# A change to a kernel

A Trainium2 kernel in raw Bass. Each change is traced through the code before it is run; then its result is given, and at the end why.

## The inputs

From the reference program:

~~~python
D_MODEL = 1024
BATCH = 1
SEQ = 128
DEPTH = 2
DEC_BATCH = 1
DEC_SEQ = 512
PAST_LEN = 128
GRID_W = 64
N_MIXERS = 4
N_DELTA = len(range(0, DEPTH, N_MIXERS))
N_CONV = len(range(1, DEPTH, N_MIXERS))
N_FOURIER = len(range(2, DEPTH, N_MIXERS))
N_POOL = len(range(3, DEPTH, N_MIXERS))
N_DENSE = len(range(0, DEPTH, 2))
N_MOE = len(range(1, DEPTH, 2))
LIN_HEADS = 8
LIN_DK = 128
LIN_DV = 128
LIN_QK = LIN_HEADS * LIN_DK
LIN_V = LIN_HEADS * LIN_DV
CHUNK = 64
SHORT_CONV = 3
FOURIER_GROUPS = 4
POOL_WINDOWS = (2, 4, 8, 16)
POOL_GROUP = D_MODEL // len(POOL_WINDOWS)
D_FF = 2816
N_EXPERTS = 8
TOP_K = 2
D_EXPERT = 1408
NORM_EPS = 1e-6
kernel_name = "hybrid_deltanet_conv_fourier_pool_dit_step"
_drawn_inputs = setup_inputs
def setup_inputs(seed: int = 0) -> dict:
    key = jax.random.key(seed)
    ks = iter(jax.random.split(key, 40))
    f32 = jnp.float32
    D = D_MODEL
    H = LIN_HEADS
    def nrm(shape, scale):
        return jax.random.normal(next(ks), shape, f32) * scale
    dt = jnp.exp(jax.random.uniform(next(ks), (N_DELTA, 2, H), f32, math.log(1e-3), math.log(0.1)))
    dt_bias = dt + jnp.log(-jnp.expm1(-dt))
    a_log = jnp.log(jax.random.uniform(next(ks), (N_DELTA, 2, H), f32, 1.0, 16.0))
    return {
        "x_prompt": nrm((BATCH, SEQ, D), 1.0),
        "x_sample": nrm((DEC_BATCH, DEC_SEQ, D), 1.0),
        "state_fwd": nrm((DEC_BATCH, N_DELTA, H, LIN_DK, LIN_DV), 0.2),
        "state_bwd": nrm((DEC_BATCH, N_DELTA, H, LIN_DK, LIN_DV), 0.2),
        "c": nrm((DEC_BATCH, D), 1.0),
        "c_ctx": nrm((D,), 1.0),
        "norm_w": 1.0 + nrm((DEPTH, 2, D), 0.05),
        "mod_w": nrm((DEPTH, D, 6 * D), 0.5 * D ** -0.5),
        "mod_b": nrm((DEPTH, 6 * D), 0.02),
        "dn_w_in": nrm((N_DELTA, D, 2 * LIN_QK + 2 * LIN_V + 4 * H), D ** -0.5),
        "dn_conv": nrm((N_DELTA, SHORT_CONV, 2 * LIN_QK + LIN_V), SHORT_CONV ** -0.5),
        "dn_a_log": a_log,
        "dn_dt_bias": dt_bias,
        "dn_norm": 1.0 + nrm((N_DELTA, LIN_DV), 0.05),
        "dn_w_out": nrm((N_DELTA, LIN_V, D), LIN_V ** -0.5),
        "sc_w_in": nrm((N_CONV, D, 3 * D), D ** -0.5),
        "sc_conv": nrm((N_CONV, SHORT_CONV, D), SHORT_CONV ** -0.5),
        "sc_w_out": nrm((N_CONV, D, D), D ** -0.5),
        "fn_w_out": nrm((N_FOURIER, D, D), D ** -0.5),
        "pl_w": nrm((N_POOL, len(POOL_WINDOWS), POOL_GROUP, POOL_GROUP), POOL_GROUP ** -0.5),
        "pl_scale": 1.0 + nrm((N_POOL, D), 0.1),
        "ffn_w13": nrm((N_DENSE, D, 2 * D_FF), D ** -0.5),
        "ffn_w2": nrm((N_DENSE, D_FF, D), D_FF ** -0.5),
        "moe_router": nrm((N_MOE, D, N_EXPERTS), D ** -0.5),
        "moe_router_b": nrm((N_MOE, N_EXPERTS), 0.01),
        "moe_w13": nrm((N_MOE, N_EXPERTS, D, 2 * D_EXPERT), D ** -0.5),
        "moe_w2": nrm((N_MOE, N_EXPERTS, D_EXPERT, D), D_EXPERT ** -0.5),
        "final_norm": 1.0 + nrm((D,), 0.05),
    }
def setup_inputs(seed=0):
    import zlib
    import numpy as np
    out = dict(_drawn_inputs(seed))
    spreads = {}
    factors = {'dn_norm': 3.878, 'moe_router_b': 15.88}
    for name, (base, spread) in spreads.items():
        noise = np.random.default_rng([zlib.crc32(name.encode()), seed]).standard_normal(out[name].shape)
        drawn = base * np.exp(spread * noise) if base else spread * noise
        out[name] = __import__('jax').numpy.asarray(drawn.astype(out[name].dtype))
    for name, factor in factors.items():
        out[name] = (out[name] * factor).astype(out[name].dtype)
    return out
~~~

## The kernel

This version passes the check below. Parts that the changes do not touch are left out, as marked.

~~~python
from contextlib import ExitStack
import concourse.bass as bass
from concourse import mybir
F32 = mybir.dt.float32
F32R = mybir.dt.float32r
ALU = mybir.AluOpType
ACT = mybir.ActivationFunctionType
AX = mybir.AxisListType
P = 128
D = 1024
KT = D // P
TC, TS = 128, 512
T = TC + TS
TT = T // P
HALF = T // 2
GRID = 64
CH = 64
H = 8
E = 8
FT = 11
EPS = 1e-6
UNIT = FT * 2 * P
QK_SCALE = float(P) ** -0.5
U_DN_IN, N_DN_IN = 0, 16
U_DN_OUT, N_DN_OUT = 16, 4
U_FFN, N_FFN = 20, 2
U_SC_IN, N_SC_IN = 52, 12
U_SC_OUT, N_SC_OUT = 64, 4
U_MOE = 68
PER_EXPERT = 16
CAP = 192
SLOTS = [(0, 0, P), (1, P, CAP - P)]
MAX_PASS = -(-T // CAP)
MAX_ITEMS = E + 2 * T // CAP
FAR = 4096.0
DOWN_K = [(0, 2), (2, 2), (4, 2), (6, 2), (8, 1), (9, 1), (10, 1)]
M_UNITS = FT + len(DOWN_K)
M_UNIT = KT * 2 * P
N_MOD = 24
N_SLOT = 6
MOD_PER_HEAD = 6
MOD_COL = 400
DOWN = [(0, 0, 2), (1, 2, 2), (2, 4, 2), (3, 6, 1), (4, 7, 1)]
C_NORM, C_FINAL, C_CONV, C_COND = 0, 32, 40, 112
C_MODB, C_SCCONV, C_DNNORM = 0, 96, 120
N_PAR1, N_PAR2 = 128, 121
PER_HEAD = dict(raw=32, s_init=32, conv=15, silu=4, sqr=2, ssum=2, rs=2, qn=1, kn=1, tok_t=2, ktok=1, vtok=1,
                hcol=2, trig=2, grow=2, er=2, dm=10, ex=2, em=2, qe=2, gram=1, qk=1, lt=10, intra=2, ke=2,
                ml=12, x0=2, p=12, pcopy=10, xm=8, xtm=10, xup=10, xtup=12,
                ks0=10, vp0=10, vnm0=10, vn0=10, om0=10, dsm0=10, sup0=10, ocp0=10,
                ks1=10, vp1=10, vnm1=10, vn1=10, om1=10, dsm1=10, sup1=10, ocp1=10,
                sz=1, hsq=2, st_out=32, osq=1, omm=1, oroot=1, ors=1, onrm=1, oready=1)
def build(nc, x_prompt, x_sample, state_fwd, state_bwd, c, c_ctx, norm_w, mod_w, mod_b, dn_w_in, dn_conv,
          dn_a_log, dn_dt_bias, dn_norm, dn_w_out, sc_w_in, sc_conv, sc_w_out, ffn_w13, ffn_w2,
          moe_router, moe_router_b, moe_w13, moe_w2, final_norm, y_prompt, y_sample, new_fwd, new_bwd):
    scratch = nc.dram_tensor("projected", (4 * H, P, T), F32, kind="Internal").ap()
    ctx = ExitStack()
    with ctx:
        def sb(name, shape, dt=F32, stack=ctx):
            return stack.enter_context(nc.sbuf_tensor(name, shape, dt))
        sems = {}
        def sem(name):
            if name not in sems:
                sems[name] = ctx.enter_context(nc.semaphore(name))
            return sems[name]
# ... lines 66 to 88 left out
        g_now = sb("g_now", [P, TT])
        items = sb("items", [P, MAX_ITEMS + 2], mybir.dt.int32)
        slots = sb("slots", [P, CAP])
        small = sb("small", [P, 6, TT * 2 * H])
        weights = ExitStack()
# ... lines 94 to 100 left out
        with ExitStack() as dense:
            a_hi = sb("a_hi", [P, KT, T], F32R, dense)
            a_lo = sb("a_lo", [P, KT, T], F32R, dense)
            with ExitStack() as hid:
                act_hi = sb("act_hi", [P, FT, T], F32R, hid)
# ... lines 106 to 123 left out
            with ExitStack() as rt:
                sb("rt_gap", [P, 2 * FT * T], F32, rt)
                sm = sb("sm", [P, 6, TT, E], F32, rt)
                cmp_gt = sb("cmp_gt", [P, TT, E, E], F32, rt)
                cmp_eq = sb("cmp_eq", [P, TT, E, E], F32, rt)
                before = sb("before", [P, E, E], F32, rt)
# ... lines 130 to 132 left out
                n_of = sb("n_of", [P, 2, E], F32, rt)
                first = sb("first", [P, E + 1], F32, rt)
                nth = sb("nth", [P, MAX_ITEMS + 1, E], F32, rt)
                mine = sb("mine", [P, MAX_ITEMS + 1, E], F32, rt)
                picked = sb("picked", [P, MAX_ITEMS + 1, E], F32, rt)
                item_e = sb("item_e", [P, MAX_ITEMS + 1], F32, rt)
        with ExitStack() as delta:
            oall = sb("oall", [P, H, T], F32, delta)
# ... lines 141 to 150 left out
            ml = sb("ml", [P, 2, TT, P], F32, delta)
            xx = sb("xx", [P, 2, TT, P], F32, delta)
            xt = sb("xt", [P, 2, TT, P], F32, delta)
            pp = sb("pp", [P, 2, TT, P], F32, delta)
            it = sb("it", [P, 2, TT, P], F32, delta)
            qe = sb("qe", [P, 2, T], F32, delta)
            st = sb("st", [P, 2, 2, P], F32, delta)
            vp = sb("vp", [P, 2, P], F32, delta)
            vn = sb("vn", [P, 2, P], F32, delta)
            hcol = sb("hcol", [P, 5, 2, TT], F32, delta)
            hconv = sb("hconv", [P, 3, 3], F32, delta)
        weights.close()
        with ExitStack() as moe:
            m_raw = [sb(f"m_raw{s}", [P, M_UNIT], F32, moe) for s in range(2)]
            m_hi = [sb(f"m_hi{s}", [P, M_UNIT], F32R, moe) for s in range(3)]
            m_lo = [sb(f"m_lo{s}", [P, M_UNIT], F32R, moe) for s in range(3)]
            sb("m_gap", [P, 6 * UNIT - 8 * M_UNIT], F32, moe)
            he_hi = sb("he_hi", [P, KT, CAP], F32R, moe)
            he_lo = sb("he_lo", [P, KT, CAP], F32R, moe)
            hid_hi = sb("hid_hi", [P, FT, CAP], F32R, moe)
            hid_lo = sb("hid_lo", [P, FT, CAP], F32R, moe)
            m_sg = sb("m_sg", [P, CAP], F32, moe)
            m_prod = sb("m_prod", [P, CAP], F32, moe)
            pick = sb("pick", [P, TT, CAP], F32R, moe)
            item_slot = sb("item_slot", [P, TT, MAX_ITEMS + 1], F32, moe)
            item_gate = sb("item_gate", [P, TT, MAX_ITEMS + 1], F32, moe)
            sb("m_gap2", [P, 2 * KT * T - (2 * KT + 2 * FT + 2 + TT) * CAP - 2 * TT * (MAX_ITEMS + 1)], F32, moe)
            ht_hi = sb("ht_hi", [P, TT, D], F32R, moe)
            ht_lo = sb("ht_lo", [P, TT, D], F32R, moe)
            y_hi = sb("y_hi", [P, 2, D], F32R, moe)
            y_lo = sb("y_lo", [P, 2, D], F32R, moe)
            back = sb("back", [P, 2, T], F32R, moe)
            g_slot = sb("g_slot", [P, 2], F32, moe)
        ytok = xtok
        psum = ctx.enter_context(nc.psum_tensor("psum", [P, 8, 512], F32))
        psf = psum[:, :, :].rearrange("p b c -> p (b c)")
        def wide(k):
            return psf[:, 1024 * k:1024 * k + T]
        def tiles(ap):
            return ap.rearrange("p (t c) -> p t c", t=TT)
        def halves(b):
            return psum[:, b:b + 2, 0:HALF]
        def two(ap):
            return ap.rearrange("p (a c) -> p a c", a=2)
        SPANS = [(0, TC, 0), (TC, T, 1)]
        block = ctx.enter_context(nc.Block())
        @block.sync
        def _(sp):
            for dst, src in [
                (par1[C_NORM:C_NORM + 32, :], norm_w.rearrange("l n (k p) -> (l n k) p", p=P)),
                (par1[C_FINAL:C_FINAL + 8, :], final_norm.rearrange("(k p) -> k p", p=P)),
                (par1[C_CONV:C_CONV + 72, :], dn_conv.rearrange("o j (k p) -> (o j k) p", p=P)),
                (par1[C_COND:C_COND + 8, :], c_ctx.rearrange("(k p) -> k p", p=P)),
                (par1[C_COND + 8:C_COND + 16, :], c.rearrange("o (k p) -> (o k) p", p=P)),
                (par2[C_SCCONV:C_SCCONV + 24, :], sc_conv.rearrange("o j (k p) -> (o j k) p", p=P)),
                (par2[C_DNNORM:C_DNNORM + 1, :], dn_norm),
                (par2[C_MODB:C_MODB + 48, :], mod_b[0].rearrange("(k p) -> k p", p=P)),
                (par2[C_MODB + 48:C_MODB + 96, :], mod_b[1].rearrange("(k p) -> k p", p=P)),
# ... lines 209 to 215 left out
            ]:
                sp.dma_start(dst, src).then_inc(sem("params"), 16)
            def load(s, dst_src):
                for dst, src in dst_src:
                    sp.dma_start(dst, src).then_inc(sem(f"loaded{s}"), 16)
            def square_unit(w, u, s):
                dst = raw[s][:, 0:KT * 256].rearrange("p (k m) -> p k m", k=KT)
                src = w.rearrange("(k p) m -> p k m", p=P)[:, :, bass.ds(u * 256, 256)]
                load(s, [(dst[:, 0:4, :], src[:, 0:4, :]), (dst[:, 4:8, :], src[:, 4:8, :])])
            def gated_unit(w, j, s, up):
                dst = raw[s][:, 0:KT * 256].rearrange("p (k g m) -> p k g m", k=KT, g=2)
                src = w.rearrange("(k p) m -> p k m", p=P)
                load(s, [(dst[:, :, 0, :], src[:, :, bass.ds(j * P, P)]),
                         (dst[:, :, 1, :], src[:, :, bass.ds(j * P + up, P)])])
            def down_unit(w, row0, m0, nm, s):
                dst = raw[s][:, 0:FT * nm * P].rearrange("p (k m) -> p k m", k=FT)
                src = w[bass.ds(row0, FT * P), m0 * P:(m0 + nm) * P].rearrange("(k p) m -> p k m", p=P)
                load(s, [(dst[:, 0:6, :], src[:, 0:6, :]), (dst[:, 6:FT, :], src[:, 6:FT, :])])
            def pairs(n, fn, free, base, before):
                for s in range(2):
                    if before is not None:
                        sp.wait_ge(sem(before[0]), before[1] - 1 + s)
                    fn(0, s)
                if n > 1:
                    with sp.Fori(1, n) as i:
                        for s in range(2):
                            sp.wait_ge(sem(free), i * 2 + (base + s - 1))
                            fn(i, s)
            def expert_units(u0, w13, w2, j0, row0, up):
                with sp.Fori(0, 5) as i:
                    for s in range(2):
                        sp.wait_ge(sem("split"), i * 2 + u0 + (s - 1))
                        gated_unit(w13, i * 2 + s + j0, s, up)
                sp.wait_ge(sem("split"), u0 + 9)
                gated_unit(w13, j0 + 10, 0, up)
                for n, m0, nm in DOWN:
                    sp.wait_ge(sem("split"), u0 + 10 + n)
                    down_unit(w2, row0, m0, nm, (11 + n) % 2)
            def mod_unit(i, s):
                dst = m_slot[s][:, 0:KT * 256].rearrange("p (k m) -> p k m", k=KT)
                src = mod_w[0].rearrange("(k p) m -> p k m", p=P)[:, :, bass.ds(i * (N_SLOT * 256) + s * 256, 256)]
                sp.dma_start(dst, src).then_inc(sem(f"mod_in{s}"), 16)
            for s in range(N_SLOT):
                mod_unit(0, s)
# ... lines 260 to 282 left out
            def m_load(j, turn, dst_src):
                sp.wait_ge(sem(f"m_split{j % 2}"), turn + (j // 2 + 1))
                for dst, src in dst_src:
                    sp.dma_start(dst, src).then_inc(sem(f"m_loaded{j % 2}"), 16)
            sp.wait_ge(sem("items"), 1)
            n_items = sp.value_load(items[0:1, MAX_ITEMS + 1:MAX_ITEMS + 2], min_val=1, max_val=MAX_ITEMS)
            def m_gated(x, tiles_):
                e = sp.value_load(items[0:1, bass.ds(x, 1)], min_val=0, max_val=E - 1)
                turn = x * (M_UNITS // 2)
                src13 = w13_all[bass.ds(e * D, D), :].rearrange("(k p) m -> p k m", p=P)
                for j in tiles_:
                    dst = m_raw[j % 2][:, :].rearrange("p (k g m) -> p k g m", k=KT, g=2)
                    m_load(j, turn, [(dst[:, :, g, :], src13[:, :, (g * FT + j) * P:(g * FT + j + 1) * P])
                                     for g in range(2)])
                return e, turn
# ... lines 298 to 310 left out
        def head_wait(eng, name, h, k):
            eng.wait_ge(sem(name), h * PER_HEAD[name] + k)
        def m_cols(j):
            return M_UNIT if j < FT else DOWN_K[j - FT][1] * D
        def m_low(eng, x, j):
            n, q = m_cols(j), j % 3
            eng.wait_ge(sem("m_high"), x * M_UNITS + (j + 1))
            eng.tensor_tensor(m_lo[q][:, 0:n], m_raw[j % 2][:, 0:n], m_hi[q][:, 0:n].bitcast(F32), ALU.subtract)\
            .then_inc(sem(f"m_split{j % 2}"), 1)
        @block.gpsimd
        def _(pool):
            steps = [0]
            def step(ins):
                steps[0] += 1
                ins.then_inc(sem("mask"), 1)
                pool.wait_ge(sem("mask"), steps[0])
# ... lines 327 to 347 left out
            pool.memset(eps[:, :], EPS).then_inc(sem("masks"), 1)
            def split(u, s, cols, loaded, first=False):
                pool.wait_ge(sem(f"loaded{s}"), loaded)
                if not first:
                    pool.wait_ge(sem("multiplied"), u - 1)
                pool.tensor_tensor(w_hi[s][:, 0:cols], raw[s][:, 0:cols], zero[:, :].broadcast_to([P, cols]), ALU.add)\
                    .then_inc(sem("hi"), 1)
                pool.wait_ge(sem("hi"), u + 1)
                pool.tensor_tensor(w_lo[s][:, 0:cols], raw[s][:, 0:cols], w_hi[s][:, 0:cols].bitcast(F32),
                                   ALU.subtract).then_inc(sem("split"), 1)
            def loads(u, s, offset):
                return (u - s + (offset + 2)) * 16
            def pairs(n, u0, offset):
                with pool.Fori(0, n) as i:
                    for s in range(2):
                        u = i * 2 + (u0 + s)
                        split(u, s, KT * 256, loads(u, s, offset))
            def expert_units(u0, offset):
                with pool.Fori(0, 5) as i:
                    for s in range(2):
                        u = i * 2 + u0 + s
                        split(u, s, KT * 256, loads(u, s, offset))
                split(u0 + 10, 0, KT * 256, loads(u0 + 10, 0, offset))
                for n, m0, nm in DOWN:
                    s = (11 + n) % 2
                    split(u0 + 11 + n, s, FT * nm * P, loads(u0 + 11 + n, s, offset))
            def head_products():
                with pool.Fori(0, H) as h:
                    W = lambda name, k: head_wait(pool, name, h, k)
                    def masked(l):
                        for d in range(2):
                            if l == 1:
                                W("xtup", d + 1)
                            W("p", 2 * l - 1 + d)
                            pool.tensor_tensor(ml[:, d, :, :], lt[:, d, :, :],
                                               level[:, l, :].unsqueeze(1).broadcast_to([P, TT, P]), ALU.mult)\
                                .then_inc(sem("ml"), 1)
# ... lines 385 to 415 left out
        def order(d):
            cc = [(0, 0, 0), (0, 0, 1)]
            ss = [(1, 1 + i // 2, i % 2) for i in range(TS // CH)]
            return cc + ss if d == 0 else cc[::-1] + ss[::-1]
        @block.tensor
        def _(pe):
            def wide_mm(k, lhsT, rhs, name):
                pe.matmul(wide(k)[:, 0:512], lhsT, rhs[:, 0:512], start=True, stop=True)
                pe.matmul(wide(k)[:, 512:T], lhsT, rhs[:, 512:T], start=True, stop=True).then_inc(sem(name), 1)
            def tile_mm(k, lhs, rhs, name):
                for t in range(TT):
                    mm = pe.matmul(wide(k)[:, t * P:(t + 1) * P], lhs(t), rhs(t), start=True, stop=True)
                mm.then_inc(sem(name), 1)
            def unit(u, s, kts, nm, mov_hi, mov_lo, first=False):
                pe.wait_ge(sem("split"), u + 1)
                if not first:
# ... lines 432 to 442 left out
            def square_units(n, u0, mov_hi, mov_lo):
                start = 0
                if u0 == 0:
                    for s in range(2):
                        unit(s, s, KT, 2, mov_hi, mov_lo, first=True)
                    start = 1
                if n > start:
                    with pe.Fori(start, n) as i:
                        for s in range(2):
                            unit(i * 2 + (u0 + s), s, KT, 2, mov_hi, mov_lo)
            def modulation():
                pe.wait_ge(sem("cond"), 2)
                with pe.Fori(0, N_MOD // N_SLOT) as i:
                    for s in range(N_SLOT):
                        pe.wait_ge(sem(f"mod_in{s}"), i * 16 + 16)
                        w = m_slot[s][:, 0:KT * 256].rearrange("p (k m) -> p k m", k=KT)
                        for m in range(2):
                            for k in range(KT):
                                mm = pe.matmul(psum[:, 0, bass.ds(i * (4 * N_SLOT) + (4 * s + 2 * m), 2)],
                                               w[:, k, m * P:(m + 1) * P], cond[:, k, :],
                                               start=(k == 0), stop=(k == KT - 1))
                        mm.then_inc(sem("mod_used"), 1)
            def next_modulation(h, tiles_):
                for i in tiles_:
                    pe.wait_ge(sem(f"loaded{i % 2}"),
                               h * (8 * MOD_PER_HEAD) + 16 * (N_DN_IN + i // 2 + 1))
                    w = raw[i % 2][:, 0:KT * P].rearrange("p (k m) -> p k m", k=KT)
                    for k in range(KT):
                        mm = pe.matmul(psum[:, 7, bass.ds(h * (2 * MOD_PER_HEAD) + (MOD_COL + 2 * i), 2)],
                                       w[:, k, :], cond[:, k, :], start=(k == 0), stop=(k == KT - 1))
                    mm.then_inc(sem("mod_used"), 1)
            def norm(q):
                pe.wait_ge(sem("sq_added"), (KT - 1) * (q + 1))
                for a in range(2):
                    mm = pe.matmul(psum[:, a, 0:HALF], ones[:, :], rstd[:, a * HALF:(a + 1) * HALF],
                                   start=True, stop=True)
                mm.then_inc(sem("norm_sum"), 1)
            def output_sum(h):
                head_wait(pe, "osq", h, 1)
                wide_mm(2, ones[:, :], ot[:, 1, :], "omm")
            def head(h, before):
                W = lambda name, k: head_wait(pe, name, h, k)
# ... lines 485 to 533 left out
                for j in range(10):
                    for d in range(2):
                        kind, t, hh = order(d)[j]
                        R = slice(CH * hh, CH * hh + CH)
# ... lines 538 to 556 left out
                    for d in range(2):
                        kind, t, hh = order(d)[j]
                        R = slice(CH * hh, CH * hh + CH)
# ... lines 560 to 564 left out
                    for d in range(2):
                        kind, t, hh = order(d)[j]
                        R = slice(CH * hh, CH * hh + CH)
# ... lines 568 to 576 left out
            def expert(u0, hidden):
                with pe.Fori(0, 5) as i:
                    for s in range(2):
                        unit(i * 2 + u0 + s, s, KT, 2, a_hi, a_lo)
                unit(u0 + 10, 0, KT, 2, a_hi, a_lo)
                for n, m0, nm in DOWN:
                    if n == 0:
                        pe.wait_ge(sem("act_lo"), hidden + (FT + 1))
                    unit(u0 + 11 + n, (11 + n) % 2, FT, nm, act_hi, act_lo)
            def gather(x):
                pe.wait_ge(sem("picked"), x + 1)
                for b in range(4):
                    for k in (2 * b, 2 * b + 1):
                        for n, src in enumerate((ht_hi, ht_lo)):
                            for t in range(TT):
                                mm = pe.matmul(psum[:, b, (k % 2) * CAP:(k % 2 + 1) * CAP],
                                               src[:, t, k * P:(k + 1) * P], pick[:, t, :],
                                               start=(n == 0 and t == 0), stop=(n == 1 and t == TT - 1))
                    mm.then_inc(sem("gathered"), 1)
            def turn_back(x):
                for i, s0, ns in SLOTS:
                    for t in range(TT):
                        pe.transpose(wide(2 + i)[0:ns, t * P:(t + 1) * P], pick[:, t, s0:s0 + ns].bitcast(F32), ident)
                for i, s0, ns in SLOTS:
                    for t in range(TT):
                        mm = pe.matmul(psum[0:ns, 2 * i + 5, 256:257], pick[:, t, s0:s0 + ns].bitcast(F32),
                                       g_now[:, t:t + 1], start=(t == 0), stop=(t == TT - 1))
                mm.then_inc(sem("turned"), 1)
            def scatter(x):
                pe.wait_ge(sem("y_split"), x * 2 + 2)
                for m in range(KT):
                    if m >= 2:
                        pe.wait_ge(sem("added"), x * KT + (m + 1))
                    for n, (i, s0, ns) in enumerate(SLOTS):
                        for v, src in enumerate((y_hi, y_lo)):
                            for c0, c1 in ((0, 512), (512, T)):
                                mm = pe.matmul(wide(2 + m % 2)[:, c0:c1], src[0:ns, i, m * P:(m + 1) * P],
                                               back[0:ns, i, c0:c1], start=(n == 0 and v == 0), stop=(n == 1 and v == 1))
                    mm.then_inc(sem("scattered"), 1)
            def routed(x):
                for j in range(M_UNITS):
# ... lines 618 to 626 left out
                    if j < FT:
# ... lines 628 to 631 left out
                        for g in range(2):
                            for k in range(KT):
                                c = (2 * k + g) * P
                                for n, (w, v) in enumerate(((wh, he_hi), (wh, he_lo), (wl, he_hi))):
                                    mm = pe.matmul(psum[:, q, g * CAP:(g + 1) * CAP], w[:, c:c + P], v[:, k, :],
                                                   start=(k == 0 and n == 0), stop=(k == KT - 1 and n == 2))
                        mm.then_inc(sem("multiplied"), 1)
                        continue
                    k0, nk = DOWN_K[j - FT]
                    if j == FT:
                        pe.wait_ge(sem("turned_out"), x * 2 + 2)
# ... lines 643 to 646 left out
                    for k in range(nk):
                        for i, s0, ns in SLOTS:
                            for n, (v, w) in enumerate(((hid_hi, wh), (hid_hi, wl), (hid_lo, wh))):
                                for a in range(2):
                                    mm = pe.matmul(psum[0:ns, 4 + 2 * i + a, :], v[:, k0 + k, s0:s0 + ns],
# ... lines 652 to 672 left out
            pe.wait_ge(sem("x_evac"), TT)
            square_units(8, U_DN_IN, a_hi, a_lo)
            pe.wait_ge(sem("wab_lo"), 1)
            pe.wait_ge(sem("evacuated"), N_DN_IN)
            for t in range(TT):
                for k in range(KT):
                    for n, (x_, w_) in enumerate(((a_hi, wab_hi), (a_hi, wab_lo), (a_lo, wab_hi))):
                        mm = pe.matmul(psum[:, 0, t * 32:(t + 1) * 32], x_[:, k, t * P:(t + 1) * P], w_[:, k, :],
                                       start=(k == 0 and n == 0), stop=(k == KT - 1 and n == 2))
            mm.then_inc(sem("ab_mm"), 1)
            pe.wait_ge(sem("g_ready"), 1)
            for d in range(2):
                pe.matmul(psum[:, 2, 40 * d:40 * d + 40], tri[:, d, :],
                          tab[:, 0, d, :, :].rearrange("p h t -> p (h t)"), start=True, stop=True)
            pe.matmul(psum[:, 3, 0:80], same[:, 6, :], tab[:, 0, :, :, :].rearrange("p d h t -> p (d h t)"),
                      start=True, stop=True).then_inc(sem("gc_mm"), 1)
            pe.wait_ge(sem("tab"), 3)
            head(0, False)
            with pe.Fori(1, H) as h:
                head(h, True)
            output_sum(H - 1)
            pe.wait_ge(sem("act_lo"), 1)
            square_units(2, U_DN_OUT, act_hi, act_lo)
            norm(1)
            pe.wait_ge(sem("h_lo"), 2 * KT)
            with pe.Fori(0, N_FFN) as e:
                expert(e * PER_EXPERT + U_FFN, e * FT)
            pe.wait_ge(sem("evacuated"), U_SC_IN)
            norm(2)
            pe.wait_ge(sem("h_lo"), 3 * KT)
            square_units(6, U_SC_IN, a_hi, a_lo)
            pe.wait_ge(sem("cy_split"), 2)
            square_units(2, U_SC_OUT, a_hi, a_lo)
            norm(3)
            pe.wait_ge(sem("h_lo"), 4 * KT)
            for n, src in enumerate((a_hi, a_lo)):
                for t in range(TT):
                    i = n * TT + t
                    if i >= 2:
                        pe.wait_ge(sem("ht"), i - 1)
                    for k in range(KT):
                        mm = pe.transpose(psum[:, 4 + 2 * (i % 2) + k // 4, (k % 4) * P:(k % 4 + 1) * P],
                                          src[:, k, t * P:(t + 1) * P].bitcast(F32), ident)
                    mm.then_inc(sem("ht_t"), 1)
            pe.wait_ge(sem("wrt_lo"), 1)
            for t in range(TT):
                for k in range(KT):
                    for n, (x_, w_) in enumerate(((a_hi, wrt_hi), (a_hi, wrt_lo), (a_lo, wrt_hi))):
                        mm = pe.matmul(psum[:, 2, t * E:(t + 1) * E], x_[:, k, t * P:(t + 1) * P], w_[:, k, :],
                                       start=(k == 0 and n == 0), stop=(k == KT - 1 and n == 2))
            mm.then_inc(sem("router_mm"), 1)
            pe.wait_ge(sem("sel"), 1)
            pe.matmul(psum[:, 0, 0:TT * E], earlier[:, :], sel[:, :, :].rearrange("p t e -> p (t e)"),
                      start=True, stop=True)
            pe.matmul(psum[:, 1, 0:TT * E], ones[:, :], sel[:, :, :].rearrange("p t e -> p (t e)"),
                      start=True, stop=True).then_inc(sem("counted"), 1)
            pe.wait_ge(sem("items"), 1)
            pe.wait_ge(sem("ht"), 2 * TT)
            n_items = pe.value_load(items[0:1, MAX_ITEMS + 1:MAX_ITEMS + 2], min_val=1, max_val=MAX_ITEMS)
            gather(0)
            with pe.Fori(0, n_items) as x:
                routed(x)
            scatter(n_items)
            norm(4)
            for t in range(TT):
                if t == 0:
                    pe.wait_ge(sem("y_scaled"), 2 * KT)
                if t >= 2:
                    pe.wait_ge(sem("y_evac"), t - 1)
                for k in range(KT):
                    mm = pe.transpose(psum[:, 2 + 2 * (t % 2) + k // 4, (k % 4) * P:(k % 4 + 1) * P],
                                      yT[:, k, t * P:(t + 1) * P], ident)
                mm.then_inc(sem("y_t"), 1)
        @block.scalar
        def _(act):
            def norm(q, ready, count):
                act.wait_ge(sem(ready), count)
                for k in range(KT):
                    if k >= 2:
                        act.wait_ge(sem("sq_added"), (KT - 1) * q + max(1, k - 2))
                    act.activation(sq[:, k % 2, :], xT[:, k, :], ACT.Square).then_inc(sem("squared"), 1)
                act.wait_ge(sem("norm_sum"), q + 1)
                act.activation(two(ms[:, :]), halves(0), ACT.Sqrt, scale=1.0 / D, bias=eps[:, :])\
                    .then_inc(sem("rms"), 1)
            def norm_hi(q, n):
                for k in range(KT):
                    for i, (c0, c1, w) in enumerate(SPANS):
                        act.wait_ge(sem("h_scaled"), 2 * (KT * q + k) + i + 1)
                        act.activation(a_hi[:, k, c0:c1], hp[:, k % 2, c0:c1], ACT.Identity,
                                       bias=mod[:, 24 * n + k, w:w + 1]).then_inc(sem("h_hi"), 1)
            def evac_stage(u, i, s):
                act.wait_ge(sem("multiplied"), u + 1)
                if i is not None:
                    act.wait_ge(sem(f"stored{s}"), i * 16)
                act.activation(stage[:, s, :, :].rearrange("p m (a c) -> p (m a) c", a=2),
                               psum[:, 4 * s:4 * s + 4, 0:HALF], ACT.Copy).then_inc(sem("evacuated"), 1)
                act.wait_ge(sem("evacuated"), u + 1)
                act.dma_start(scratch.rearrange("(u m) p t -> u p m t", m=2)[bass.ds(u, 1)]
                              .rearrange("o p m t -> p (o m) t"), stage[:, s, :, :]).then_inc(sem(f"stored{s}"), 16)
            def fetch(h):
                act.dma_start(praw[:, :, :], scratch.rearrange("(g h) p t -> h p g t", g=4)[bass.ds(h, 1)]
                              .rearrange("o p g t -> p (o g) t")).then_inc(sem("raw"), 32)
            def output_square(h):
                act.activation(ot[:, 1, :], ot[:, 0, :], ACT.Square).then_inc(sem("osq"), 1)
            def output_root(h):
                head_wait(act, "omm", h, 1)
                act.activation(ot[:, 1, :], wide(2), ACT.Sqrt, scale=1.0 / P, bias=eps[:, :])\
                    .then_inc(sem("oroot"), 1)
            def head(h, before, more):
                W = lambda name, k: head_wait(act, name, h, k)
                act.wait_ge(sem("head"), h + 1)
                if before:
                    output_square(h - 1)
                for d, src in enumerate((state_fwd, state_bwd)):
                    act.dma_start(st[:, 1, d, :], src[0, 0, bass.ds(h, 1)].rearrange("o k v -> (o k) v"))\
                        .then_inc(sem("s_init"), 16)
                for n, i in enumerate((1, 0)):
                    W("conv", 5 * (n + 1))
                    act.activation(cv[:, i, :], cv[:, i, :], ACT.Silu).then_inc(sem("silu"), 1)
# ... lines 792 to 795 left out
                act.activation(cv[:, 2, :], cv[:, 2, :], ACT.Silu).then_inc(sem("silu"), 1)
                for n, dst in enumerate((er[:, 1, :], qe[:, 0, :])):
                    W("ssum", n + 1)
                    act.activation(dst, wide(1 - n), ACT.Sqrt, bias=eps[:, :]).then_inc(sem("hsq"), 1)
                if before:
                    output_root(h - 1)
                for d in (1, 0):
                    W("grow", 2 - d)
                    W("dm", 10 - 5 * d)
                    W("kn", 1)
                    act.activation(ee[:, d, :, :], ee[:, d, :, :], ACT.Exp).then_inc(sem("ex"), 1)
                for d in (1, 0):
                    act.activation(er[:, d, :], wide(d), ACT.Exp).then_inc(sem("er"), 1)
                W("tok_t", 1)
                act.activation(vtok[:, :, :], tiles(wide(3)), ACT.Copy).then_inc(sem("vtok"), 1)
# ... lines 811 to 824 left out
                for j in range(10):
                    for d in range(2):
                        kind, t, hh = order(d)[j]
                        R = slice(CH * hh, CH * hh + CH)
# ... lines 829 to 833 left out
                    for d in range(2):
# ... lines 835 to 837 left out
                        act.activation(ot[:, d, cols], psum[:, 4 * d + 2, 0:CH], ACT.Copy).then_inc(sem(f"ocp{d}"), 1)
                for d, dst in enumerate((new_fwd, new_bwd)):
                    W(f"sup{d}", 2)
                    act.dma_start(dst[0, 0, bass.ds(h, 1)].rearrange("o k v -> (o k) v"), st[:, 0, d, :])\
                        .then_inc(sem("st_out"), 16)
            def gate_unit(u, s, j):
                act.wait_ge(sem("multiplied"), u + 1)
                act.wait_ge(sem("evacuated"), u)
                act.activation(two(sg[:, :]), halves(4 * s), ACT.Silu).then_inc(sem("silu_g"), 1)
                act.wait_ge(sem("evacuated"), u + 1)
                act.activation(act_hi[:, bass.ds(j, 1), :].rearrange("p o c -> p (o c)"), prod[:, :],
                               ACT.Copy).then_inc(sem("act_hi"), 1)
            def expert(u0):
                with act.Fori(0, 5) as i:
                    for s in range(2):
                        gate_unit(i * 2 + u0 + s, s, i * 2 + s)
                gate_unit(u0 + 10, 0, FT - 1)
# ... lines 855 to 871 left out
            act.wait_ge(sem("negabs"), 1)
            act.activation(small[:, 1, :], small[:, 1, :], ACT.Exp).then_inc(sem("e_negabs"), 1)
            act.wait_ge(sem("e_negabs"), 1)
            act.activation(small[:, 1, :], small[:, 1, :], ACT.Ln, bias=ones[:, 0:1]).then_inc(sem("ln1p"), 1)
            act.activation(alog[:, :], alog[:, :], ACT.Exp).then_inc(sem("ea"), 1)
            act.wait_ge(sem("ab_mm"), 1)
            act.wait_ge(sem("ab_read"), 1)
            act.activation(small[:, 3, :].rearrange("p (t c) -> p t c", t=TT),
                           psum[:, 0, 0:160].rearrange("p (t c) -> p t c", t=TT)[:, :, 16:32], ACT.Exp,
                           scale=-1.0).then_inc(sem("e_b"), 1)
            act.wait_ge(sem("gc"), 1)
            act.activation(small[:, 4, :], small[:, 4, :], ACT.Exp).then_inc(sem("e_gc"), 1)
            act.wait_ge(sem("gdiff"), 1)
            act.activation(tab[:, 4, :, :, :].rearrange("p d h t -> p (d h t)"), small[:, 5, :], ACT.Exp)\
                .then_inc(sem("tab"), 1)
            act.wait_ge(sem("stored0"), 16 * 8)
# ... lines 888 to 892 left out
                head(h, True, True)
            head(H - 1, True, False)
            act.wait_ge(sem("head"), H + 1)
            output_square(H - 1)
            output_root(H - 1)
            act.wait_ge(sem("oready"), H)
            act.activation(act_hi[:, 0:H, :], oall[:, :, :], ACT.Copy).then_inc(sem("o_hi"), 1)
            norm(1, "evacuated", U_FFN)
            norm_hi(1, 1)
            with act.Fori(0, N_FFN) as e:
                expert(e * PER_EXPERT + U_FFN)
            norm(2, "evacuated", U_SC_IN)
            act.wait_ge(sem("alpha"), 4)
            norm_hi(2, 0)
            with act.Fori(0, 2) as i:
                for s in range(2):
                    u = i * 2 + (U_SC_IN + s)
                    act.wait_ge(sem("multiplied"), u + 1)
                    act.activation(cu[:, bass.ds(i * 4 + 2 * s, 2), :].rearrange("p m (a c) -> p (m a) c", a=2),
                                   psum[:, 4 * s:4 * s + 4, 0:HALF], ACT.Copy).then_inc(sem("evacuated"), 1)
            act.wait_ge(sem("evacuated"), U_SC_IN + N_SC_IN)
            act.activation(a_hi[:, :, :], cy[:, :, :], ACT.Copy).then_inc(sem("cy_hi"), 1)
            norm(3, "evacuated", U_MOE)
            norm_hi(3, 1)
            for i in range(2 * TT):
                act.wait_ge(sem("ht_t"), i + 1)
                act.activation((ht_hi if i < TT else ht_lo)[:, i % TT, :], psum[:, 4 + 2 * (i % 2):6 + 2 * (i % 2), :]
                               .rearrange("p b c -> p (b c)"), ACT.Copy).then_inc(sem("ht"), 1)
            act.wait_ge(sem("rt_shift"), 1)
            act.activation(sm[:, 1, :, :], sm[:, 1, :, :], ACT.Exp).then_inc(sem("rt_exp"), 1)
            def gathered(x):
                for b in range(4):
                    act.wait_ge(sem("gathered"), x * 4 + (b + 1))
                    act.activation(he_hi[:, 2 * b:2 * b + 2, :].rearrange("p k c -> p (k c)"), psum[:, b, 0:2 * CAP],
                                   ACT.Copy).then_inc(sem("he_hi"), 1)
            def m_high(x, j):
                n, q = m_cols(j), j % 3
                act.wait_ge(sem(f"m_loaded{j % 2}"), x * (16 * M_UNITS) + 32 * (j // 2 + 1))
                act.wait_ge(sem("multiplied"), x * M_UNITS + (U_MOE + j - 2))
                act.activation(m_hi[q][:, 0:n], m_raw[j % 2][:, 0:n], ACT.Copy).then_inc(sem("m_high"), 1)
            def routed(x):
                for j in range(M_UNITS):
                    if j + 2 < M_UNITS:
                        m_high(x, j + 2)
                    else:
                        m_high(x + 1, j + 2 - M_UNITS)
                    if j == FT - 1:
                        act.wait_ge(sem("turned"), x + 1)
                        for i, s0, ns in SLOTS:
                            act.activation(g_slot[0:ns, i:i + 1], psum[0:ns, 2 * i + 5, 256:257], ACT.Copy)\
                                .then_inc(sem("g_slot"), 1)
                            act.activation(back[0:ns, i, :], wide(2 + i)[0:ns, :], ACT.Copy).then_inc(sem("turned_out"), 1)
                    if j < FT:
                        act.wait_ge(sem("multiplied"), x * M_UNITS + (U_MOE + j + 1))
                        act.wait_ge(sem("m_prod"), x * FT + (j + 1))
                        act.activation(m_sg[:, :], psum[:, j % 3, 0:CAP], ACT.Silu).then_inc(sem("m_silu"), 1)
                        act.wait_ge(sem("m_prod"), x * FT + (j + 2))
                        act.activation(hid_hi[:, j, :], m_prod[:, :], ACT.Copy).then_inc(sem("hid_hi"), 1)
# ... lines 951 to 957 left out
            act.wait_ge(sem("items"), 1)
            n_items = act.value_load(items[0:1, MAX_ITEMS + 1:MAX_ITEMS + 2], min_val=1, max_val=MAX_ITEMS)
            gathered(0)
            m_high(0, 0)
# ... lines 962 to 966 left out
        def _(dve):
            def norm(q, w_of, out=None):
                for k in range(1, KT):
                    dve.wait_ge(sem("squared"), KT * q + k + 1)
                    if k > 1:
                        dve.wait_ge(sem("sq_added"), (KT - 1) * q + k - 1)
                    dve.tensor_tensor(rstd[:, :], sq[:, 0, :] if k == 1 else rstd[:, :], sq[:, k % 2, :], ALU.add)\
                        .then_inc(sem("sq_added"), 1)
                dve.wait_ge(sem("rms"), q + 1)
                dve.reciprocal(rstd[:, :], ms[:, :]).then_inc(sem("rstd"), 1)
                dve.wait_ge(sem("rstd"), q + 1)
                n = q % 2
                def scaled(k):
                    if out is None and k >= 2:
                        dve.wait_ge(sem("h_lo"), KT * q + k - 1)
                    for c0, c1, w in SPANS:
                        dst = hp[:, k % 2, c0:c1] if out is None else out[:, k, c0:c1]
                        dve.scalar_tensor_tensor(out=dst, in0=xT[:, k, c0:c1], scalar=w_of(k, w), in1=rstd[:, c0:c1],
                                                 op0=ALU.mult, op1=ALU.mult)\
                            .then_inc(sem("h_scaled" if out is None else "y_scaled"), 1)
                def rest(k):
                    for i, (c0, c1, w) in enumerate(SPANS):
                        dve.wait_ge(sem("h_hi"), 2 * (KT * q + k) + i + 1)
                        ins = dve.scalar_tensor_tensor(out=a_lo[:, k, c0:c1], in0=hp[:, k % 2, c0:c1],
                                                       scalar=mod[:, 24 * n + k, w:w + 1],
                                                       in1=a_hi[:, k, c0:c1].bitcast(F32),
                                                       op0=ALU.add, op1=ALU.subtract)
                    ins.then_inc(sem("h_lo"), 1)
                scaled(0)
                if out is None:
                    for k in range(KT):
                        if k + 1 < KT:
                            scaled(k + 1)
                        rest(k)
                else:
                    for k in range(1, KT):
                        scaled(k)
# ... lines 1004 to 1018 left out
            def a_of(n):
                return lambda k, w: alpha[:, n, k, w:w + 1]
            PIECES = [(0, 0, TC, 0), (0, TC, HALF - TC, 1), (1, 0, HALF, 1)]
            def residual(u, s, m_of, nm, gmod, last=None):
                dve.wait_ge(sem("multiplied"), u + 1)
                for m in range(nm):
                    for b, c0, n, w in PIECES:
                        xs = xT[:, bass.ds(m_of + m, 1), b * HALF + c0:b * HALF + c0 + n]\
                            .rearrange("p o c -> p (o c)")
                        ins = dve.scalar_tensor_tensor(out=xs, in0=psum[:, 4 * s + 2 * m + b, c0:c0 + n],
                                                       scalar=mod[:, bass.ds(m_of + (gmod + m), 1), w], in1=xs,
                                                       op0=ALU.mult, op1=ALU.add)
                ins.then_inc(sem("evacuated"), 1)
            def out_units(u0, gmod):
                with dve.Fori(0, 2) as i:
                    for s in range(2):
                        residual(i * 2 + (u0 + s), s, i * 4 + 2 * s, 2, gmod)
            def gate_unit(u, s, j, n0):
                dve.wait_ge(sem("silu_g"), n0 + 1)
                dve.wait_ge(sem("act_lo"), n0 + 1)
                dve.tensor_tensor(two(prod[:, :]), two(sg[:, :]), halves(4 * s + 2), ALU.mult)\
                    .then_inc(sem("evacuated"), 1)
                dve.wait_ge(sem("act_hi"), n0 + 1)
                dve.tensor_tensor(act_lo[:, bass.ds(j, 1), :].rearrange("p o c -> p (o c)"), prod[:, :],
                                  act_hi[:, bass.ds(j, 1), :].rearrange("p o c -> p (o c)").bitcast(F32),
                                  ALU.subtract).then_inc(sem("act_lo"), 1)
            def expert(u0, n0):
# ... lines 1046 to 1049 left out
                for n, m0, nm in DOWN:
# ... lines 1051 to 1059 left out
                    ins.then_inc(sem("evacuated"), 1)
            def conv(dst, src, w, tag, n0):
                def lat(ap):
                    return ap[:, TC:T].rearrange("p (r c) -> p r c", c=GRID)
                dve.tensor_scalar(dst, src, w(1), None, ALU.mult).then_inc(sem(tag), 1)
                dve.wait_ge(sem(tag), n0 + 1)
                taps = [(dst[:, 1:TC], src[:, 0:TC - 1], w(0)),
# ... lines 1067 to 1074 left out
            def output_reciprocal(h):
                head_wait(dve, "oroot", h, 1)
                dve.reciprocal(ot[:, 1, :], ot[:, 1, :]).then_inc(sem("ors"), 1)
            def output_norm(h):
                head_wait(dve, "ors", h, 1)
                dve.scalar_tensor_tensor(out=ot[:, 1, :], in0=ot[:, 0, :], scalar=col2[:, C_DNNORM:C_DNNORM + 1],
                                         in1=ot[:, 1, :], op0=ALU.mult, op1=ALU.mult).then_inc(sem("onrm"), 1)
            def output_gate(h):
                head_wait(dve, "onrm", h, 1)
                head_wait(dve, "silu", h, 4)
                dst = oall[:, h, :] if isinstance(h, int) else oall[:, bass.ds(h, 1), :].rearrange("p o c -> p (o c)")
                dve.tensor_tensor(dst, ot[:, 1, :], zs[:, :], ALU.mult).then_inc(sem("oready"), 1)
            def head(h, before):
                W = lambda name, k: head_wait(dve, name, h, k)
# ... lines 1089 to 1107 left out
                def unit_norm(n, i, root, nm, sc):
                    W("hsq", n + 1)
                    dve.reciprocal(root, root).then_inc(sem("rs"), 1)
                    W("rs", n + 1)
                    W("sqr", n + 1)
                    dve.scalar_tensor_tensor(out=cv[:, i, :], in0=cv[:, i, :], scalar=sc, in1=root,
                                             op0=ALU.mult, op1=ALU.mult).then_inc(sem(nm), 1)
# ... lines 1115 to 1162 left out
                for j in range(10):
                    for d in range(2):
                        kind, t, hh = order(d)[j]
                        R = slice(CH * hh, CH * hh + CH)
# ... lines 1167 to 1282 left out
            def step(ins):
                rt[0] += 1
                ins.then_inc(sem("rt"), 1)
                dve.wait_ge(sem("rt"), rt[0])
# ... lines 1287 to 1291 left out
            step(dve.tensor_reduce(red(0).rearrange("p t o -> p (t o)"), lg, AX.X, ALU.max))
            dve.tensor_tensor(sm[:, 1, :, :], lg, wideE(red(0)), ALU.subtract).then_inc(sem("rt_shift"), 1)
            dve.wait_ge(sem("rt_exp"), 1)
            step(dve.tensor_reduce(red(1).rearrange("p t o -> p (t o)"), sm[:, 1, :, :], AX.X, ALU.add))
            step(dve.reciprocal(red(2), red(1)))
# ... lines 1297 to 1336 left out
            NI = MAX_ITEMS + 1
# ... lines 1338 to 1352 left out
            step(dve.tensor_copy(items[:, 0:NI], item_e[:, :]))
            dve.tensor_copy(items[:, NI:NI + 1], first[:, E:E + 1]).then_inc(sem("items"), 1)
            dve.wait_ge(sem("items"), 1)
            dve.wait_ge(sem("ht"), 2 * TT)
# ... lines 1357 to 1362 left out
            def pick_tokens(x):
                for t in range(TT):
                    ins = dve.tensor_scalar(pick[:, t, :], slots[:, :], item_slot[:, t, bass.ds(x, 1)], None,
                                            ALU.is_equal)
                ins.then_inc(sem("picked"), 1)
            def gathered_low(x):
                for b in range(4):
                    dve.wait_ge(sem("he_hi"), x * 4 + (b + 1))
                    dve.tensor_tensor(he_lo[:, 2 * b:2 * b + 2, :].rearrange("p k c -> p (k c)"),
                                      psum[:, b, 0:2 * CAP],
                                      he_hi[:, 2 * b:2 * b + 2, :].rearrange("p k c -> p (k c)").bitcast(F32),
                                      ALU.subtract).then_inc(sem("he_lo"), 1)
            def add_scattered(x):
                for m in range(KT):
                    dve.wait_ge(sem("scattered"), x * KT + (m + 1))
                    for c0, c1, w in SPANS:
                        ins = dve.scalar_tensor_tensor(out=xT[:, m, c0:c1], in0=wide(2 + m % 2)[:, c0:c1],
                                                       scalar=mod[:, 40 + m, w:w + 1], in1=xT[:, m, c0:c1],
                                                       op0=ALU.mult, op1=ALU.add)
                    ins.then_inc(sem("added"), 1)
# ... lines 1383 to 1425 left out
_INS = ['x_prompt', 'x_sample', 'state_fwd', 'state_bwd', 'c', 'c_ctx', 'norm_w', 'mod_w', 'mod_b', 'dn_w_in',
        'dn_conv', 'dn_a_log', 'dn_dt_bias', 'dn_norm', 'dn_w_out', 'sc_w_in', 'sc_conv', 'sc_w_out', 'ffn_w13',
        'ffn_w2', 'moe_router', 'moe_router_b', 'moe_w13', 'moe_w2', 'final_norm']
_OUTS = [((1, 128, 1024), 'float32'), ((1, 512, 1024), 'float32'),
         ((1, 1, 8, 128, 128), 'float32'), ((1, 1, 8, 128, 128), 'float32')]
def kernel(**inputs):
# ... lines 1432 to 1437 left out
    for name in _INS:
        a = _np.ascontiguousarray(inputs[name])
        arrays[f"in_{name}_dram"] = a
        args.append(nc.dram_tensor(f"in_{name}_dram", a.shape, _mybir.dt.from_np(a.dtype), kind="ExternalInput").ap())
    for i, (shape, dtype) in enumerate(_OUTS):
        dt = _mybir.dt.from_np(_np.dtype(dtype))
        args.append(nc.dram_tensor(f"out_{i}_dram", shape, dt, kind="ExternalOutput").ap())
# ... lines 1445 to 1448 left out
~~~

## The check

Each version is built for the chip and then run in the instruction-level simulator with its race detector on. The run must end, and the outputs must be finite and agree with the reference within bounds. A version can fail by a data race, a semaphore race, a deadlock, NaN or inf, wrong values, a read of memory that it has not written, or a refusal by the build. The simulator fills memory that was never written with NaN and refuses most reads of bytes that still belong to an earlier tile.

## Change 1, to the kernel above

~~~diff
--- before.py
+++ after.py
@@ -33,7 +33,7 @@
 MAX_PASS = -(-T // CAP)
 MAX_ITEMS = E + 2 * T // CAP
 FAR = 4096.0
-DOWN_K = [(0, 2), (2, 2), (4, 2), (6, 2), (8, 1), (9, 1), (10, 1)]
+DOWN_K = [(0, 1), (1, 1), (2, 1), (3, 2), (5, 2), (7, 2), (9, 2)]
 M_UNITS = FT + len(DOWN_K)
 M_UNIT = KT * 2 * P
 N_MOD = 24
@@ -172,15 +172,15 @@
             m_sg = sb("m_sg", [P, CAP], F32, moe)
             m_prod = sb("m_prod", [P, CAP], F32, moe)
             pick = sb("pick", [P, TT, CAP], F32R, moe)
-            item_slot = sb("item_slot", [P, TT, MAX_ITEMS + 1], F32, moe)
-            item_gate = sb("item_gate", [P, TT, MAX_ITEMS + 1], F32, moe)
-            sb("m_gap2", [P, 2 * KT * T - (2 * KT + 2 * FT + 2 + TT) * CAP - 2 * TT * (MAX_ITEMS + 1)], F32, moe)
+            sb("m_gap2", [P, 2 * KT * T - (2 * KT + 2 * FT + 2 + TT) * CAP], F32, moe)
             ht_hi = sb("ht_hi", [P, TT, D], F32R, moe)
             ht_lo = sb("ht_lo", [P, TT, D], F32R, moe)
             y_hi = sb("y_hi", [P, 2, D], F32R, moe)
             y_lo = sb("y_lo", [P, 2, D], F32R, moe)
             back = sb("back", [P, 2, T], F32R, moe)
             g_slot = sb("g_slot", [P, 2], F32, moe)
+            item_slot = sb("item_slot", [P, TT, MAX_ITEMS + 1], F32, moe)
+            item_gate = sb("item_gate", [P, TT, MAX_ITEMS + 1], F32, moe)
         ytok = xtok
         psum = ctx.enter_context(nc.psum_tensor("psum", [P, 8, 512], F32))
         psf = psum[:, :, :].rearrange("p b c -> p (b c)")
@@ -705,9 +705,9 @@
             square_units(2, U_SC_OUT, a_hi, a_lo)
             norm(3)
             pe.wait_ge(sem("h_lo"), 4 * KT)
-            for n, src in enumerate((a_hi, a_lo)):
-                for t in range(TT):
-                    i = n * TT + t
+            def tokens_back(first, last):
+                for i in range(first, last):
+                    src, t = (a_hi, a_lo)[i // TT], i % TT
                     if i >= 2:
                         pe.wait_ge(sem("ht"), i - 1)
                     for k in range(KT):
@@ -721,11 +721,13 @@
                         mm = pe.matmul(psum[:, 2, t * E:(t + 1) * E], x_[:, k, t * P:(t + 1) * P], w_[:, k, :],
                                        start=(k == 0 and n == 0), stop=(k == KT - 1 and n == 2))
             mm.then_inc(sem("router_mm"), 1)
+            tokens_back(0, 5)
             pe.wait_ge(sem("sel"), 1)
             pe.matmul(psum[:, 0, 0:TT * E], earlier[:, :], sel[:, :, :].rearrange("p t e -> p (t e)"),
                       start=True, stop=True)
             pe.matmul(psum[:, 1, 0:TT * E], ones[:, :], sel[:, :, :].rearrange("p t e -> p (t e)"),
                       start=True, stop=True).then_inc(sem("counted"), 1)
+            tokens_back(5, 2 * TT)
             pe.wait_ge(sem("items"), 1)
             pe.wait_ge(sem("ht"), 2 * TT)
             n_items = pe.value_load(items[0:1, MAX_ITEMS + 1:MAX_ITEMS + 2], min_val=1, max_val=MAX_ITEMS)
@@ -914,12 +916,12 @@
             act.activation(a_hi[:, :, :], cy[:, :, :], ACT.Copy).then_inc(sem("cy_hi"), 1)
             norm(3, "evacuated", U_MOE)
             norm_hi(3, 1)
+            act.wait_ge(sem("rt_shift"), 1)
+            act.activation(sm[:, 1, :, :], sm[:, 1, :, :], ACT.Exp).then_inc(sem("rt_exp"), 1)
             for i in range(2 * TT):
                 act.wait_ge(sem("ht_t"), i + 1)
                 act.activation((ht_hi if i < TT else ht_lo)[:, i % TT, :], psum[:, 4 + 2 * (i % 2):6 + 2 * (i % 2), :]
                                .rearrange("p b c -> p (b c)"), ACT.Copy).then_inc(sem("ht"), 1)
-            act.wait_ge(sem("rt_shift"), 1)
-            act.activation(sm[:, 1, :, :], sm[:, 1, :, :], ACT.Exp).then_inc(sem("rt_exp"), 1)
             def gathered(x):
                 for b in range(4):
                     act.wait_ge(sem("gathered"), x * 4 + (b + 1))
~~~

### Trace

1. The hunks, in order.
   - `DOWN_K` keeps seven entries and changes the k-tiles per down unit. It touches `m_raw`, `m_hi`, `m_lo` and the tail of `routed`.
   - `item_slot` and `item_gate` move behind `g_slot`, and `m_gap2` grows by their size.
   - On TensorE the transposes become `tokens_back`, called as (0, 5) after the router and (5, 10) after the counting matmuls. Banks 4-7, semaphores `ht_t` and `ht`.
   - On ScalarE the router `Exp` moves ahead of the ten `ht` copies. Semaphores `rt_shift` and `rt_exp`.

2. `DOWN_K`: does it still cover every k-tile? It covers 0, 1, 2, 3-4, 5-6, 7-8, 9-10, so 11 tiles each once. `M_UNITS` stays 11+7=18, so `j % 2` and `j % 3` keep their phase between items. `m_cols` gives 1024 for j=11..13 and 2048 for j=14..17, within `M_UNIT`=2048. `m_high` and `m_low` take the same `m_cols`, so split widths agree. Can the loaded count differ? `32 * (j // 2 + 1)` needs two DMAs per unit for both widths; both widths existed before at other positions. The down load, the waits on hidden tiles and the start/stop flags are in the left-out parts of sync and `routed`. The printed `v[:, k0 + k, ...]` indexes by k0, and first and last units still begin at 0 and end at 10.

3. Space and place of the moved tables. `MAX_ITEMS` = 8+1280//192 = 14, so each table is 5*15=75 floats. `m_gap2` gains 150, so `ht_hi` stays at the end of `a_lo`. From there: `ht_hi`/`ht_lo` 10240, `y_hi`/`y_lo` to 14336, `back` to 15616, `g_slot` to 15618, tables 15618-15768 plus any padding. The two tables take 600 bytes per partition; the total cannot be formed.

4. Which older bytes lie beneath the tables? `rt` begins with `rt_gap` of 14080; `sm` ends at 14320, `cmp_gt` at 14640, `cmp_eq` at 14960, `before` at 15024. Three left-out lines hold U floats. Then `n_of`, `first`, `nth`, `mine`, `picked`, `item_e` add 16+9+360+15=400, ending at 15424+U. An overlap with `item_slot` needs U above 194. Tiles of [P, TT, E] would give 120, but those lines are left out, so this remains a risk rather than a finding. `item_e` is copied to `items` before the table code, and `mine` would be reached only with U above 329.

5. Who writes the tables, and before which read? `pick_tokens` reads `item_slot`; their computation falls in left-out DVE lines. The printed `dve.wait_ge(sem("ht"), 2 * TT)` remains, and in the old layout the tables covered `a_hi`/`a_lo`, which needed exactly that wait. The new place no longer covers operands of the transposes. The name and shapes are unchanged, so every writer still reaches them. Earlier delta tiles may have used the new bytes; the left-out declarations do not show which.

6. Circular waiting? TensorE: router matmuls after `wrt_lo`, `router_mm`, then i=0 and 1 without a wait, i=2 needs `ht`>=1, i=4 needs 3. ScalarE first waits `rt_shift`, which DVE issues after the router's logits and a reduction; the printed part of that chain needs nothing from `ht`. `Exp` then gives `rt_exp`, and copies i=0..4 follow `ht_t` 1..5. `sel` comes from DVE after `rt_exp`. TensorE does the counting, then i=5 needs `ht`>=4, i=9 needs 8; ScalarE has no other wait between. DVE reaches the `ht`>=10 wait only after `items`, which needs `counted`, issued before `tokens_back(5, ...)`. The chain has no cycle.

7. Banks. Can the later transposes collide with the router? Transposes write 4+2*(i%2)+k//4, so 4-5 and 6-7. The router uses bank 2 and the counts banks 0 and 1. DVE reading logits or counts meets no transpose. Reuse: i=2 rewrites banks 4-5 after `ht`>=1, the copy of i=0. The last residual's reads of 4-7 precede norm 3, and TensorE waits `h_lo`>=4*KT. The Trainium skill states that collisions go by bank and quadrant, and these are disjoint. `gather(0)` still follows `items` and `ht`>=10.

8. Does `ht` writing harm live routing tiles? `ht_hi` and `ht_lo` occupy 0-10240, inside `rt_gap`; `sm` starts at 14080. DVE's routing work can run beside the copies. The moved `Exp` reads and writes `sm[:, 1]` after `rt_shift`, and the DVE reduction waits `rt_exp`.

9. Python scope: `mm` is local inside `tokens_back`, so `router_mm` is attached to the outer router matmul, and the transposes raise `ht_t` on their own last instruction. `first` shadows only within the function. Both halves sum to i=0..9, `src` being `a_hi` for 0-4.

10. Weighing: no printed line gives a fault. The riskiest access is the write of `item_slot` at its new address, ordered after the transposes by `dve.wait_ge(sem("ht"), 2 * TT)` but overlapping routing tiles if the three unseen ones are large. The forecast is a pass, with wrong values from that overlap as the main alternative.

Verdict before the run: it passes the check (chance of passing: 79 in 100).

### Result

The version passed the check.

## Why change 1 passed

A near version failed with a data race:

~~~text
RaceCondition: Single-core race (core 0)
WRITE(item_gate) without proper synchronization with prior op READ(a_lo) which is PE instruction #9997, but this WRITE is only synchronized with PE instructions through #9967.
Prior Instruction I-4921 :  PE Matmult out=[dt.float32@psum_set+2688:[[4096, 128], [1, 128]]] in=[dt.float32@same_set:[[896, 128], [1, 128]], dt.float32@a_lo_set+3584:[[5120, 128], [1, 128]]] start_tensor_calc=True stop_tensor_calc=True is_transpose=True tile_size=(128, 128) tile_position=(0, 0) 
[cut]
~~~

From that version to this one:

~~~diff
--- before.py
+++ after.py
@@ -173,7 +173,5 @@
             m_prod = sb("m_prod", [P, CAP], F32, moe)
             pick = sb("pick", [P, TT, CAP], F32R, moe)
-            item_slot = sb("item_slot", [P, TT, MAX_ITEMS + 1], F32, moe)
-            item_gate = sb("item_gate", [P, TT, MAX_ITEMS + 1], F32, moe)
-            sb("m_gap2", [P, 2 * KT * T - (2 * KT + 2 * FT + 2 + TT) * CAP - 2 * TT * (MAX_ITEMS + 1)], F32, moe)
+            sb("m_gap2", [P, 2 * KT * T - (2 * KT + 2 * FT + 2 + TT) * CAP], F32, moe)
             ht_hi = sb("ht_hi", [P, TT, D], F32R, moe)
             ht_lo = sb("ht_lo", [P, TT, D], F32R, moe)
@@ -182,4 +180,6 @@
             back = sb("back", [P, 2, T], F32R, moe)
             g_slot = sb("g_slot", [P, 2], F32, moe)
+            item_slot = sb("item_slot", [P, TT, MAX_ITEMS + 1], F32, moe)
+            item_gate = sb("item_gate", [P, TT, MAX_ITEMS + 1], F32, moe)
         ytok = xtok
         psum = ctx.enter_context(nc.psum_tensor("psum", [P, 8, 512], F32))
~~~

The easiest break was the late reading of `a_lo`. Change 1 issues `tokens_back(5, 2 * TT)` after the matmuls that raise `counted`, so `a_lo` is read later than any wait on `counted` covers.

In the near version `item_gate` lay inside `a_lo`: 45*192 = 8640 floats, plus 75 for `item_slot`, give 8715. `a_lo` starts at 5120, so before any padding `item_gate` covers 3595 to 3670 of it.

The message names the read at `a_lo_set+3584`, 128 wide. This is k=5, t=3, i=8, and `psum_set+2688` agrees: bank 5, column 128. It is the 30th transpose after the counting matmuls, and 9997-9967 = 30. The write was therefore ordered only through those matmuls, likely by `counted`. Its line is left out.

In the kernel before, all ten transposes came ahead of the router and counting matmuls, so the same wait covered them.

The version that passed declares both tables after `g_slot`, from 15618 floats past the end of `a_lo` plus any padding, outside every transpose operand. The deciding rule comes from the message: a write over bytes that another engine reads must be synchronized with that read. A chip run of either version: not run.

The trace in hindsight. The forecast was right, but partly by a wrong cause. Step 3 decided it by placing the tables beyond `a_lo`, and step 5 saw that they no longer cover transpose operands.

Step 5 is false in "which needed exactly that wait": the near version kept `dve.wait_ge(sem("ht"), 2 * TT)`, yet its `item_gate` write was synchronized with PE only through #9967. Its "covered `a_hi`/`a_lo`" is also too wide: the old tables lay at 8640 to 8790 plus any padding, inside `a_lo` alone.

Step 10 is false in "ordered after the transposes by": that wait did not order the write; the new address makes the order needless.

Step 4 is false in "before the table code": the `ht` wait directly follows the two copies into `items`, so the `item_gate` write, which came before that wait, came before those copies too.

Step 4 also rested on the unseen U, steps 2 and 5 partly on left-out lines. The pass settles, for the simulator, that no overlap with routing tiles did damage and that the new `DOWN_K` agrees with the left-out code.

To carry over. When reads move behind the instruction whose semaphore used to cover them, find every tile laid over their operand and check which wait orders its first write. A later wait on the same engine does not protect a write that may come before it.
